# A change to a kernel

A Trainium2 kernel in raw Bass. Each change is traced through the code before it is run; then its result is given, and at the end why.

## The inputs

From the reference program:

~~~python
D_MODEL = 1024
BATCH = 1
SEQ = 256
DEPTH = 4
CTX_LEN = 256
GRID_W = 64
N_MIXERS = 3
WIDTH = D_MODEL
POOL_WINDOWS = (2, 4, 8, 16)
N_POOL_GROUPS = 4
POOL_GROUP = WIDTH // N_POOL_GROUPS
HEAD_DIM = 64
N_HEADS = WIDTH // HEAD_DIM
WIN_ROWS_MAX = 8
WIN_COLS = 16
CONV_WIDTH = 3
EPS = 1e-6
N_POOL_LAYERS = (DEPTH + 2) // 3
N_NA_LAYERS = (DEPTH + 1) // 3
N_CONV_LAYERS = DEPTH // 3
DEPTH_2 = 2
CHUNK = 64
D_HEAD = 64
QBLOCK = 128
ROPE_THETA = 10000.0
A_HEADS = 4
A_DV = 2 * D_HEAD
B_HEADS = 8
B_LOOKBACK = 8
B_BAND = (B_LOOKBACK + 1) * CHUNK
B_MAX_REL = 256
B_REL_SIZE = CHUNK + B_MAX_REL
C_HEADS = 4
C_DV = 2 * D_HEAD
N_BRANCH = 3
D_FF = 2816
A_QK = A_HEADS * 2 * D_HEAD
A_V = A_HEADS * A_DV
B_QKV = B_HEADS * D_HEAD
C_QK = C_HEADS * D_HEAD
C_V = C_HEADS * C_DV
SPLITS = (A_QK, A_QK, A_V, B_QKV, B_QKV, B_QKV, C_QK, C_QK, C_V, C_V, N_BRANCH * D_MODEL)
IN_COLS = sum(SPLITS)
_drawn_inputs = setup_inputs
def setup_inputs(seed=0):
    out = dict(first_inputs(seed))
    for name, value in second_inputs(seed + 1).items():
        if name != "x":
            out[name + "_2"] = value
    return out
def setup_inputs(seed=0):
    import zlib
    import numpy as np
    out = dict(_drawn_inputs(seed))
    spreads = {}
    factors = {'norm_g': 2.746,
     'na_rpb': 8.0,
     'conv_db': 8.0,
     'ffn1_norm_2': 3.905,
     'a_q_norm_2': 7.157,
     'a_k_norm_2': 6.998,
     'a_lambda_k1_2': 3.426,
     'a_subln_2': 13.165,
     'b_q_norm_2': 8.0,
     'b_k_norm_2': 8.0,
     'c_out_norm_2': 6.845,
     'ffn2_norm_2': 3.981,
     'b_rel_bias_2': 3.465}
    for name, (base, spread) in spreads.items():
        noise = np.random.default_rng([zlib.crc32(name.encode()), seed]).standard_normal(out[name].shape)
        drawn = base * np.exp(spread * noise) if base else spread * noise
        out[name] = __import__('jax').numpy.asarray(drawn.astype(out[name].dtype))
    for name, factor in factors.items():
        out[name] = (out[name] * factor).astype(out[name].dtype)
    return out
~~~

## The kernel

This version passes the check below. Parts that the changes do not touch are left out, as marked.

~~~python
from contextlib import ExitStack
import concourse.bass as bass
from concourse import mybir
F32 = mybir.dt.float32
F32R = mybir.dt.float32r
ALU = mybir.AluOpType
ACT = mybir.ActivationFunctionType
AX = mybir.AxisListType
P = 128
D = 1024
SEQ = 256
NT = SEQ // P
KC = D // P
EPS = 1e-6
DEPTH = 4
HD = 64
# ... lines 17 to 32 left out
ADA_ORDER = (0, 2, 1, 3) + tuple(range(4, DEPTH * ADA_COLS))
ADA_AT = {"p0_in": {5: 4, 7: 5, 9: 6, 11: 7, 13: 8, 15: 9},
          "na_in": {5: 10, 7: 11, 9: 12, 11: 13, 13: 14, 15: 15, 17: 16, 19: 17},
          "cv_in": {5: 18, 9: 19, 13: 20, 26: 21}, "p3_in": {5: 22, 11: 23}}
def ada_sent(stage, g):
    places = ADA_AT.get(stage, {})
# ... lines 39 to 42 left out
AQ, AK, AV, BQ, BK, BV, CQ, CK, CV, CG, GATES = 0, 512, 1024, 1536, 2048, 2560, 3072, 3328, 3584, 4096, 4608
# ... lines 44 to 53 left out
NA_UNITS = 16
# ... lines 55 to 69 left out
PLAN = [("p0_in", 16, 4), ("p0_grp", 2, 2), ("p0_out", 8, 2), ("na_in", 32, 8), ("na_out", 8, 2),
# ... lines 71 to 82 left out
def ada_of(stage, n):
    return {g - 4 * n: a for g, a in ADA_AT.get(stage, {}).items() if g // 4 == n}
class Signal:
    def __init__(self, sem, name, marks):
        self.sem, self.name, self.n, self.marks = sem, name, 0, marks
    def one(self, what):
        self.n += 1
        self.marks[self.name, what] = self.n
        return 1
    def count(self, what):
        return self.marks.get((self.name, what), 1)
def on(base, step, i):
    return base if i is None else i * step + base
def free(ap, dims, at=0):
# ... lines 97 to 102 stand in the diff
            return ctx.enter_context(nc.sbuf_tensor(name, shape, dt))
        def sem(name):
            return ctx.enter_context(nc.semaphore(name))
# ... lines 106 to 108 left out
        xt_hi = [sb("xt_hi", [P, KC, SEQ], F32R)]
        xt_lo = [sb("xt_lo", [P, KC, SEQ], F32R)]
# ... lines 111 to 115 left out
        pt = sb("pt", [P, 2048])
        ident = sb("ident", [P, P])
# ... lines 118 to 120 left out
        mods = sb("mods", [P, DEPTH * 24, 2])
        gains = sb("gains", [P, DEPTH, 2, KC])
        cond = sb("cond", [P, KC, 32])
# ... lines 124 to 133 left out
        xt_hi.append(nc.alloc_sbuf_tensor_at("xt_hi_ctx", [P, KC, SEQ], F32R, offset=where))
        xt_lo.append(nc.alloc_sbuf_tensor_at("xt_lo_ctx", [P, KC, SEQ], F32R, offset=where + KC * SEQ * 4))
        qk_hi = nc.alloc_sbuf_tensor_at("qk_hi", [P, 24, SEQ], F32R, offset=where)
        proj_r = nc.alloc_sbuf_tensor_at("proj_r", [P, NT * IN_COLS], F32R, offset=nc.lookup_mloc(proj).addr)
        ps = ctx.enter_context(nc.psum_tensor("ps", [P, 8, 512], F32))
        raw_in = [sem(f"raw_in{s}") for s in range(SLOTS)]
        ada_in = [[sem(f"ada_in{u}{k}") for k in range(4)] for u in range(2)]
        ada_used, ada_copied, ada_turned, ada_summed, ada_read = (
            sem(x) for x in ("ada_used", "ada_copied", "ada_turned", "ada_summed", "ada_read"))
        hi_done = sem("hi_done")
        lo_done = sem("lo_done")
        group_used = sem("group_used")
        acc_free = [sem("acc_free0"), sem("acc_free1")]
        param_in, x_in, ctx_in, const_in = sem("param_in"), sem("x_in"), sem("ctx_in"), sem("const_in")
        bias_in = [sem("bias_in0"), sem("bias_in1")]
        scratch_in, rel_in = sem("scratch_in"), sem("rel_in")
        bias_masked = sem("bias_masked")
# ... lines 151 to 156 stand in the diff
        def reads(b, i=None):
            return on(b // 2 + 2, 1, i)
# ... lines 159 to 162 left out
        def ada_slot(k, a):
            if ada_place(a):
                return proj[:, 8192 + k * 1024:8192 + (k + 1) * 1024]
            return (pt[:, 0:1024], pt[:, 1024:2048], bias[:, 2048:3072], free(proj[:, 0:1], [[1, 1024]], 14336))[k]
# ... lines 167 to 176 left out
        def na_out_bank(u):
            return 2 if u < NA_UNITS - 3 else 4
# ... lines 179 to 183 left out
        def turn_bank(key, t, u):
            if key == "p0":
# ... lines 186 to 191 left out
        def stage_before(stage):
            return PLAN[[p[0] for p in PLAN].index(stage) - 1][0]
        def hidden_buffer(j):
            return (1, 0, 1)[j // 4]
# ... lines 196 to 203 stand in the diff
            else:
                engine.wait_ge(pe_done, pe_s.count(("sum", stage, t, nb)))
# ... lines 206 to 220 left out
        def pj(col, n, width, t=None, at=0, p0=0, p1=P):
            base = proj[p0:p1, 0:1]
            if t is None:
                return free(base, [[width, NT], [1, n]], at + col)
            return free(base, [[1, n]], at + t * width + col)
        block = ctx.enter_context(nc.Block())
        @block.sync
        def _(sp):
# ... lines 229 to 237 left out
            def ada_weights(a):
                v = I["ada_w"][ADA_ORDER[a] // ADA_COLS].rearrange("(c p) n -> p c n", p=P)
                for k in range(4):
                    before = a - 2 if a <= ADA_FIRST else a - 1
                    if before >= 0:
                        sp.wait_ge(ada_used, 4 * before + k + 1)
# ... lines 244 to 246 left out
            def load_bias(hp):
                for h, t, rq in ((h, t, rq) for h in range(2) for t in range(NT) for rq in range(2)):
                    src = bass.AP(na_rows.tensor, (2 * hp + h) * RPB_HEAD + (7 - 2 * t - rq) * RPB_C + 15,
# ... lines 250 to 252 left out
            def narrow(w, blocks, nw, stage=None, prev=None, order=None):
                v = w.rearrange("(c p) n -> p c n", p=P)
                def groups(n0, n, i=None):
                    for j in range(n * 4):
                        b = on(n0 + j // 4, 2, i)
                        c = (j % 4) * 2
                        send(v[:, c:c + 2, bass.ds(b * nw, nw)], [[nw, 2], [1, nw]], i)
# ... lines 260 to 284 left out
            def wide(w, chunks):
                k = chunks // 8
                if k > 1:
                    with sp.Fori(0, k) as i:
                        for j in range(8):
                            send(w[bass.ds(i * 1024 + j * P, P), :], [[1, D]], i)
# ... lines 291 to 298 left out
            def tables_of(l, part):
                if part == 0:
                    for k, name in enumerate(("a_q_norm_2", "a_k_norm_2")):
                        send_table(head_gain[:, k, :], bass.AP(I[name].tensor, l * HD, [[0, P], [1, HD]]))
                    for k, name in enumerate(("b_q_norm_2", "b_k_norm_2")):
                        for p in (0, HD):
                            send_table(mix_cols[p:p + HD, k:k + 1], bass.AP(I[name].tensor, l * HD, [[1, HD], [1, 1]]))
# ... lines 306 to 395 left out
        def _(act):
            parts = [0]
            def split(n, i=None):
                for _ in range(n):
# ... lines 400 to 404 left out
                    act.activation(w_hi[:, g % SLOTS, :], raw[:, g % SLOTS, :],
                                   ACT.Copy).then_inc(hi_done, 1)
# ... lines 407 to 409 left out
            load(ident[:], I["ident"], param_in)
            for name, r, n in (("c", 0, 8), ("c_ctx", 8, 8), ("ffn1_norm_2", C_FFN1, 16), ("mix_norm_2", C_MIX, 16),
                               ("ffn2_norm_2", C_FFN2, 16), ("pool_scale", C_PSCALE, 16), ("conv_dw", C_DW, 24),
                               ("conv_db", C_DB, 8)):
                load(proj[r:r + n, 0:P], bass.AP(I[name].tensor, 0, [[P, n], [1, P]]), param_in)
            load(proj[0:96, P:2 * P], bass.AP(I["ada_b"].tensor, 0, [[P, 96], [1, P]]), param_in)
            load(proj[96:128, P:2 * P], bass.AP(I["norm_g"].tensor, 0, [[P, 32], [1, P]]), param_in)
            load(x_res[:], I["x"].rearrange("a (t p) d -> p (a t) d", p=P), x_in)
            act.wait_ge(dve_done, dve_s.count("cols"))
            act.activation(free(cond[:, 0:1, 0:1], [[1, 2], [32, KC]]), free(cols[:, 0:1], [[8, 2], [1, 8]], C_COND), ACT.Silu).then_inc(act_done, act_s.one("cond"))
# ... lines 420 to 438 left out
            def rows_normed(key, t):
                act.wait_ge(dve_done, dve_s.count(("rinv", key, t)))
                act.activation(pj(t * D, D, D, t=0), stream(t), ACT.Copy, scale=rstat[:, t:t + 1]).then_inc(act_done, act_s.one(("xn", key, t)))
# ... lines 442 to 444 left out
            def gained(key, t, u, l):
                n = KC // units_of(t)
                act.wait_ge(pe_done, pe_s.count(("tp", key, t, u)))
                for f in range(u * n, (u + 1) * n):
                    v = ps[:, turn_bank(key, t, u), (f % n) * P:(f % n + 1) * P]
                    last = act.activation(v, v, ACT.Identity, scale=gains[:, l, t // 2, f:f + 1],
                                          bias=mods[:, 24 * l + f, t // 2:t // 2 + 1])
                last.then_inc(act_done, act_s.one(("full", key, t, u)))
            def high_of_tile(key, t, prev=None, half=None, some=None, by_act=()):
                n = KC // units_of(t)
                for u in some or (range(units_of(t)) if half is None else units_of_half(t, half)):
# ... lines 456 to 460 left out
                    act.activation(xt_hi[t // 2][:, u * n:(u + 1) * n, (t % 2) * P:(t % 2 + 1) * P],
                                   ps[:, turn_bank(key, t, u), 0:n * P].rearrange("p (c n) -> p c n", c=n),
                                   ACT.Copy).then_inc(act_done, act_s.one(("xhi", key, t, u)))
            def high_of_normed(key, t, prev, gain, unit=None):
                for u in range(4) if unit is None else (unit,):
                    act.wait_ge(pe_done, pe_s.count(("tp", key, t, u)))
                    tile_free(prev, t)
                    for f in (2 * u, 2 * u + 1):
                        last = act.activation(xt_hi[0][:, f, t * P:(t + 1) * P], ps[:, turn_bank(key, t, u), (f % 2) * P:(f % 2 + 1) * P],
                                              ACT.Copy, scale=cols[:, gain + f:gain + f + 1])
                    last.then_inc(act_done, act_s.one(("xhi", key, t, u)))
            def after_gated(key, prev, tiles, k):
# ... lines 473 to 478 left out
                l = {"na": 1, "cv": 2, "p3": 3}[key]
# ... lines 480 to 502 left out
            def high_of_psum(key, s, n, slot0=0, last=None, first=0):
                for k in range(n):
                    act.wait_ge(pe_done, pe_s.count(("tp", key, s, k)))
                    if last is not None:
# ... lines 507 to 517 stand in the diff
                    if streams == 1 and n == 0:
                        split(1)
                        load(free(bias[:, 0:1], [[1, 2048]]), I["bands"], table_in)
                        load(free(qt[:, 0:1, 0:1], [[1, D]]), bass.AP(I["final_g"].tensor, 0, [[0, P], [1, D]]), final_gain_in)
# ... lines 522 to 524 left out
                    if n == 2 and streams > 1:
                        load(na_rows[:, 0:NA_HEADS * RPB_HEAD], bass.AP(I["na_rpb"].tensor, 0, [[0, GRID_W], [1, NA_HEADS * RPB_HEAD]]),
                             scratch_in)
                    if n >= 2:
                        act.wait_ge(group_used, g + 4 * n + 3 + 1)
                        for s in range(streams):
                            bk = 4 * s + 2 * ((b + n) % 2)
# ... lines 532 to 537 stand in the diff
                def high_of_z(s, k):
                    act.wait_ge(pe_done, pe_s.count(("tp", name + "z", s, k)))
                    act.wait_ge(group_used, end_of(name + "_grp") + 1)
                    for c in range(2):
                        f = 2 * k + c
                        last = act.activation(xt_hi[s][:, f, :], ps[:, 4 + k, c * SEQ:(c + 1) * SEQ], ACT.Copy,
                                              scale=cols[:, C_PSCALE + 8 * j + f:C_PSCALE + 8 * j + f + 1])
# ... lines 545 to 558 stand in the diff
            def na_high(k):
                act.wait_ge(pe_done, pe_s.count(("tp", "naq", 0, k)))
                act.activation(qk_hi[:, 2 * k:2 * k + 2, :], ps[:, NA_TURN_BANK[k], :].rearrange("p (c n) -> p c n", c=2),
                               ACT.Copy, scale=0.125 if k < 4 else 1.0).then_inc(act_done, act_s.one(("qk_hi", "na", k)))
            def na_z_high(k):
                act.wait_ge(dve_done, dve_s.count(("na_z", k)))
                act.wait_ge(group_used, end_of("na_in") + 1)
                act.activation(xt_hi[0][:, 2 * k:2 * k + 2, :], ps[:, NA_Z_BANK[k], :].rearrange("p (c n) -> p c n", c=2),
                               ACT.Copy).then_inc(act_done, act_s.one(("xhi", "naz", 0, k)))
# ... lines 568 to 572 left out
            def na_layer():
                for n in range(4):
                    split(4)
                for n in range(4):
                    split(1)
# ... lines 578 to 583 stand in the diff
                        if i >= 3:
                            act.wait_ge(pe_done, pe_s.count(("na_t", i - 3, 1)))
                        act.activation(na_rows_of(i, [[512, 2], [1, 256]], 256), ps[:, 4:6, 256:512],
                                       ACT.Copy).then_inc(act_done, act_s.one(("na_c", i)))
                    if 1 <= i <= NA_UNITS:
# ... lines 589 to 597 left out
                    if i == NA_UNITS:
                        na_z_high(0)
                    if i >= 2:
                        u = i - 2
                        act.wait_ge(pe_done, pe_s.count(("na_t", u, 1)))
                        if u >= 2:
                            act.wait_ge(pe_done, pe_s.count(("na_out", u - 2)))
                        act.activation(pt[:, (u % 2) * 1024 + 512:(u % 2) * 1024 + 1024], ps[:, 7, :],
                                       ACT.Copy).then_inc(act_done, act_s.one(("na_pt", u, 1)))
                        if i == NA_UNITS:
# ... lines 608 to 615 left out
                for t in range(NT):
                    for h in range(4):
                        v = pj(4 * D - SEQ + h * HD, HD, NA_COLS, t=t)
                        r = NA_INV + 24 + 4 * t + h
                        last = act.activation(v, v, ACT.Copy, scale=rstat[:, r:r + 1])
                last.then_inc(act_done, act_s.one(("na_g", 3)))
# ... lines 622 to 628 stand in the diff
                    act.wait_ge(pe_done, pe_s.count(("tp", "cvz", 0, k)))
                    act.wait_ge(dve_done, dve_s.count("cv_pad"))
                    act.activation(free(proj[:, 0:1], [[ZT_ROW, 2], [1, SEQ]], ZT + 2 * k * ZT_ROW + 1),
                                   ps[:, CV_Z_BANK[k], :].rearrange("p (c n) -> p c n", c=2), ACT.Copy).then_inc(act_done, act_s.one(("zt", k)))
                def high_of_p(k):
                    act.wait_ge(dve_done, dve_s.count(("full", "cvp", 0, k)))
                    act.activation(xt_hi[1][:, 2 * k:2 * k + 2, :], ps[:, CV_P_BANK[k], :].rearrange("p (c n) -> p c n", c=2),
# ... lines 636 to 641 stand in the diff
                    if n == 7:
                        high_of_p(0)
                        high_of_p(1)
                        split(2)
                    if n in (5, 7):
# ... lines 647 to 653 stand in the diff
                split(1)
            def ffn(name, l):
                stage = f"{name}_in{l}"
                g, b = G0[stage], B0[stage]
                late = (name, l) == ("f1", 0)
                def pair(n, i=None, ahead=0):
                    split(4 - ahead, i)
                    act.wait_ge(group_used, on(g + 8 * n + 3 + 1, 8, i))
                    rows = pj(0, FF, FF)[:, :, bass.ds(on(n * 512, 512, i), 512)]
# ... lines 663 to 670 left out
                def high_of_hidden(j):
# ... lines 672 to 676 left out
                    act.activation(xt_hi[hidden_buffer(j)][:, 2 * (j % 4):2 * (j % 4) + 2, :], ps[:, 4 + j % 4, :].rearrange(
                        "p (c n) -> p c n", c=2), ACT.Copy).then_inc(act_done, act_s.one(("xhi", key, 0, j)))
# ... lines 679 to 700 left out
            def mix(l):
# ... lines 702 to 716 left out
                def turned(k):
                    act.wait_ge(pe_done, pe_s.count(("tp", f"q{l}", 0, k)))
                    chunk = MIX_TURNS[k][1]
                    act.activation(qt[:, chunk:chunk + 2, :], ps[:, 4 + k % 2, :].rearrange("p (c n) -> p c n", c=2),
                                   ACT.Copy, scale=0.125 if k >= 2 else 1.0).then_inc(act_done, act_s.one(("qt", l, k)))
# ... lines 722 to 732 left out
                def probabilities(i):
# ... lines 734 to 736 left out
                    act.activation(pt[:, (i % 2) * 768:(i % 2) * 768 + 384], ps[:, 6, 0:384],
                                   ACT.Copy).then_inc(act_done, act_s.one(("apt0", l, i)))
# ... lines 739 to 743 left out
                def y_high(br):
                    _, bank, hi, _ = MIX_Y[br]
                    for k in range(2):
                        act.wait_ge(pe_done, pe_s.count(("tp", f"y{br}{l}", 0, k)))
                        for c in range(2):
                            f = 2 * k + c
                            scale = mix_cols[:, 6:7] if br == 0 else mix_cols[:, 2 + f:3 + f]
                            last = act.activation(qk_hi[:, hi + f, :], ps[:, bank + k, c * SEQ:(c + 1) * SEQ], ACT.Copy, scale=scale)
                        last.then_inc(act_done, act_s.one(("xhi", f"y{br}{l}", 0, k)))
                def b_high(i):
                    act.wait_ge(pe_done, pe_s.count(("ao", l, i)))
                    act.activation(qk_hi[:, MIX_Y[1][2] + i - 4, :], ps[:, 7, 0:SEQ],
                                   ACT.Copy).then_inc(act_done, act_s.one(("xhi", f"y1{l}", 0, i - 4)))
# ... lines 757 to 802 left out
                for k in range(4):
                    act.wait_ge(pe_done, pe_s.count(("tp", f"m{l}", 0, k)))
                    act.wait_ge(group_used, end_of(stage) + 1)
                    act.activation(xt_hi[0][:, 2 * k:2 * k + 2, :], ps[:, MERGED_BANK[k], :].rearrange("p (c n) -> p c n", c=2),
                                   ACT.Copy).then_inc(act_done, act_s.one(("xhi", f"m{l}", 0, k)))
# ... lines 808 to 815 left out
                high_of_tile("p0", t, half=0)
# ... lines 817 to 820 left out
                high_of_tile("p0", t, half=0)
            split(2)
            for t in range(2 * NT):
                high_of_tile("p0", t, half=1)
# ... lines 825 to 886 left out
        def _(pe):
            held, turned = {}, set()
            def read_out(bank):
                if bank in held:
                    reader, what = held.pop(bank)
                    pe.wait_ge(reader.sem, reader.count(what))
# ... lines 893 to 903 left out
            def ada_products(a, bank):
                for k in range(4):
                    pe.wait_ge(ada_in[ada_place(a)][k], ada_loads(a))
                    for c in range(2):
                        m = 2 * k + c
                        p0 = (m % 4) * 32
                        last = pe.matmul(ps[p0:p0 + 32, bank, :], cond[:, m, :], ada_slot(k, a)[:, c * 512:(c + 1) * 512],
                                         start=m < 4, stop=m >= 4)
                    last.then_inc(ada_used, 1)
# ... lines 913 to 960 left out
            def one_block(b, g, nw, tiles, i=None, ada={}, after=None, ctx_key=None, between=None):
                pe.wait_ge(acc_free[(b - 2) % 2], reads(b - 2, i))
                for k in range(4):
                    if after is not None and k == (0 if len(tiles) > NT else 1):
                        pe.wait_ge(ada_read, after + 1)
                    s = weights(g + k, i)
                    bank = bank_of(b - 1, 3)
                    if k in ada:
                        if len(tiles) > NT:
                            pe.wait_ge(acc_free[(b - 1) % 2], reads(b - 1))
                        if min(ada) < k:
                            pe.wait_ge(ada_read, ada[k])
# ... lines 973 to 991 left out
            def turn_half(t, half):
                pe.wait_ge(dve_done, dve_s.count(("xn", "p0", t)))
                turn_units("p0", t, units_of_half(t, half))
            def start():
                def part(t, k):
                    s = weights(k) if t == 0 else k
                    if t < 2 or k % 2 == 0:
                        pe.wait_ge(dve_done, dve_s.count(("xt", "p0", t, k if t < 2 else k // 2)))
# ... lines 1000 to 1010 left out
                pe.wait_ge(ada_read, 2)
# ... lines 1012 to 1020 left out
                read_out(bank_of(0, 2))
# ... lines 1022 to 1024 left out
                read_out(bank_of(0, 3))
# ... lines 1026 to 1028 left out
                pe.wait_ge(ada_read, ADA_FIRST)
# ... lines 1030 to 1035 left out
                read_out(2)
                read_out(3)
            def blocks(stage, n, nw, key, tiles=(0, 1)):
                g, b = G0[stage], B0[stage]
                ada = [ada_of(stage, j) for j in range(n)]
                after = [max(ada[j].values(), default=None) for j in range(n)]
# ... lines 1042 to 1045 left out
                if len(tiles) > 2:
                    for bank in range(4, 8):
                        read_out(bank)
                one_block(b + 1, g + 4, nw, tiles, ada=ada[1])
                if n >= 6 and stage not in ADA_AT:
# ... lines 1051 to 1082 left out
            def turn(key, s, k, src, reader, first=0, bank=None):
                if bank is None:
                    bank = 4 + (k + first) % 4
                read_out(bank)
                for c in range(2):
                    for t in range(NT):
# ... lines 1089 to 1104 stand in the diff
                bi = B0[name + "_in"]
                if l:
                    pe.wait_ge(table_in, 16)
                    pe.wait_ge(ada_read, DEPTH * ADA_COLS)
                else:
                    pe.wait_ge(const_in, 64)
                    pe.wait_ge(ada_read, max(ADA_AT["p0_in"].values()) + 1)
                for s in range(streams):
                    for k in range(4):
                        bank = 4 + k
                        if streams > 1 and s == 0 and k in (0, 2):
                            pe.wait_ge(acc_free[(bi + 2 + k // 2) % 2], reads(bi + 2 + k // 2))
                        read_out(bank)
# ... lines 1118 to 1125 left out
                        held[bank] = (dve_s, ("xt", name + "d", s, k))
                g, b = G0[name + "_grp"], B0[name + "_grp"]
                for h in range(2):
                    s = weights(g + h)
                    pe.wait_ge(acc_free[(bi + 2 + h) % 2], reads(bi + 2 + h))
                    for t in tiles:
                        if t % 2 == 0:
                            pe.wait_ge(dve_done, dve_s.count(("xt", name + "d", t // 2, 2 * h + 1)))
                        if t == NT and h == 0:
                            for bank in range(4, 8):
                                read_out(bank)
# ... lines 1137 to 1143 left out
                    turn(name + "z", s, k, lambda t, c: pj((2 * k + c) * P, P, POOL_COLS, t=t, at=s * 2 * POOL_COLS),
                         (dve_s, ("xt", name + "z", s, k)))
# ... lines 1146 to 1152 stand in the diff
                go, bo = G0[name + "_out"], B0[name + "_out"]
                read_out(0)
                read_out(1)
# ... lines 1156 to 1165 left out
                for k in range(4):
                    out_group(k, (0, 1))
                    if streams > 1:
# ... lines 1169 to 1176 stand in the diff
                    for k in range(4):
                        out_group(k, (2, 3))
                last_chunks(name + "_out", name + "z", 4, 8, (2, 3, 0, 1)[-2 * streams:], lambda k: k, "na" if streams > 1 else "f10")
            def na_turn(k):
# ... lines 1181 to 1184 left out
                turn("naq", 0, k, src, (dve_s, ("qk_lo", "na", k)), bank=NA_TURN_BANK[k])
            def na_scores(u):
                hp, at = u // 2, (u % 2) * P
                read_out(4)
                read_out(5)
# ... lines 1190 to 1197 left out
                held[4] = held[5] = (dve_s, ("na_l", u))
            def na_turned(u):
                for c in range(2):
                    pe.wait_ge(act_done, act_s.count(("na_e", u, c)))
                    read_out(6 + c)
                    for k in range(4):
                        last = pe.transpose(ps[:, 6 + c, k * P:(k + 1) * P], na_rows_of(u, [[1, P]], c * 512 + k * P), ident[:])
                    last.then_inc(pe_done, pe_s.one(("na_t", u, c)))
                    held[6 + c] = ((act_s if c else dve_s), ("na_pt", u, c))
            def na_values(u):
# ... lines 1208 to 1210 left out
                read_out(bank)
                for k in range(4):
                    for c in range(2):
# ... lines 1214 to 1219 left out
                        last = pe.matmul(ps[c * HD:(c + 1) * HD, bank, 0:P], v, pt[:, o:o + P], start=k == 0, stop=k == 3)
                last.then_inc(pe_done, pe_s.one(("na_out", u)))
                held[bank] = (dve_s, ("na_o", u))
            def na_layer():
                g, b = G0["na_in"], B0["na_in"]
                first_block("na_in", 512, "na", turns={(1, 2): 2, (1, 3): 3})
                for j in range(1, 5):
                    one_block(b + j, g + 4 * j, 512, (0, 1, 2, 3), ada=ada_of("na_in", j),
                              after=max(ada_of("na_in", j - 1).values(), default=None), ctx_key="na" if j == 1 else None)
# ... lines 1229 to 1235 left out
                pe.wait_ge(ada_read, max(ADA_AT["na_in"].values()) + 1)
# ... lines 1237 to 1246 left out
                def out_group(k):
                    if k == 0:
                        for n in (6, 7):
                            pe.wait_ge(acc_free[(b + n) % 2], reads(b + n))
                        read_out(2)
                        read_out(3)
                    go, bo = G0["na_out"], B0["na_out"]
# ... lines 1254 to 1261 left out
                def turn_gate(k):
                    reader = dve_s if k < 3 else act_s
                    pe.wait_ge(reader.sem, reader.count(("na_g", k)))
# ... lines 1265 to 1273 left out
                for i in range(NA_UNITS + 2):
                    if i < NA_UNITS:
                        if i == 0:
                            for k in (0, 4, 8):
                                pe.wait_ge(dve_done, dve_s.count(("qk_lo", "na", k)))
                        if i % 4 == 0 and i:
                            k = i // 4
                            for n in (k, 4 + k, 8 + k):
                                pe.wait_ge(dve_done, dve_s.count(("qk_lo", "na", n)))
# ... lines 1283 to 1285 left out
                    if i == NA_UNITS:
# ... lines 1287 to 1290 left out
                    if i == NA_UNITS + 1:
# ... lines 1292 to 1300 left out
                out_group(1)
                na_values(NA_UNITS - 1)
                out_group(2)
# ... lines 1304 to 1310 stand in the diff
                def block(n):
                    one_block(b + n, g + 4 * n, 512, (0, 1), ada=ada_of("cv_in", n),
                              after=max(ada_of("cv_in", n - 1).values(), default=None), between=between.get(n))
# ... lines 1314 to 1317 left out
                    pe.wait_ge(dve_done, dve_s.count(("cv_p", k // 2)))
                    turn("cvp", 0, k, lambda t, c: pj((2 * k + c) * P, P, NA_COLS, t=t), (dve_s, ("xt", "cvp", 0, k)), bank=CV_P_BANK[k])
                between = {2: lambda: (turn_z(0), turn_z(1)), 4: lambda: (turn_z(2), turn_z(3)), 7: lambda: (turn_p(0), turn_p(1))}
# ... lines 1321 to 1327 stand in the diff
                for k in range(4):
                    s = weights(go + k)
                    if k % 2 == 0:
# ... lines 1331 to 1339 left out
                last_chunks("cv_out", "cvp", 4, 8, (0, 1), lambda k: k, "p3", 1)
            def ffn(name, l):
                blocks(f"{name}_in{l}", 2 * FF_PAIRS, 512, f"{name}{l}")
                key, stage = f"{name}h{l}", f"{name}_down{l}"
                g, b = G0[stage], B0[stage]
                gi, bi = G0[f"{name}_in{l}"] + 8 * FF_PAIRS, B0[f"{name}_in{l}"] + 2 * FF_PAIRS
# ... lines 1346 to 1386 left out
            def mix(l):
# ... lines 1388 to 1406 left out
                def scores(i):
                    for k in {0: range(4), 4: range(4, 8), 8: (8, 9)}.get(i, ()):
                        reader = act_s if k < 4 else dve_s
                        pe.wait_ge(reader.sem, reader.count(("qt", l, k)))
                    read_out(4)
                    read_out(5)
# ... lines 1413 to 1424 left out
                    held[4] = held[5] = (dve_s, ("al", l, i))
                def probabilities(i):
                    pe.wait_ge(dve_done, dve_s.count(("aj", l, i)))
                    for c in range(1 if i < 4 else 2):
                        read_out(6 + c)
                        for k in range(3):
                            last = pe.transpose(ps[:, 6 + c, k * P:(k + 1) * P], mix_rows_of(i, [[1, P]], c, k * P), ident[:])
                        last.then_inc(pe_done, pe_s.one(("at", l, i, c)))
                        held[6 + c] = ((dve_s if c else act_s), (f"apt{c}", l, i))
                def values(i):
                    if i in (0, 4, 8):
                        n = {0: 4, 4: 5, 8: 7}[i]
                        pe.wait_ge(acc_free[(b + n) % 2], reads(b + n))
                    if i < MIX_SOFT:
                        pe.wait_ge(act_done, act_s.count(("apt0", l, i)))
                        if i >= 4:
                            pe.wait_ge(dve_done, dve_s.count(("apt1", l, i)))
                    else:
                        pe.wait_ge(dve_done, dve_s.count(("al", l, i)))
                    read_out(7)
                    if 4 <= i < MIX_SOFT:
                        for t in range(NT):
                            for kt in range(t + 1):
                                for c in range(2):
                                    e = (i % 2) * 768 + c * 384 + (t + kt) * P
                                    last = pe.matmul(ps[c * HD:(c + 1) * HD, 7, t * P:(t + 1) * P],
                                                     pj(BV + (2 * (i - 4) + c) * HD, HD, IN_COLS, t=kt), pt[:, e:e + P],
                                                     start=kt == 0, stop=kt == t)
                        last.then_inc(pe_done, pe_s.one(("ao", l, i)))
                        held[7] = (dve_s, ("xt", f"y1{l}", 0, i - 4))
                        return
                    for c in range(1 if i < 4 else 2):
                        col = AV + i * P if i < 4 else CV + (2 * (i - 8) + c) * P
                        for t in range(NT):
                            for kt in range(t + 1):
                                e = (i % 2) * 768 + c * 384 + (t + kt) * P
                                w = pt[:, e:e + P] if i < MIX_SOFT else full[:, e:e + P]
                                o = (c * 2 + t) * P
                                last = pe.matmul(ps[:, 7, o:o + P], w, pj(col, P, IN_COLS, t=kt), start=kt == 0, stop=kt == t)
                    last.then_inc(pe_done, pe_s.one(("ao", l, i)))
                    held[7] = (dve_s, ("aout", l, i))
                def turn_y(br):
                    col, ready = {0: (AQ, ("y", l, 0)), 2: (BQ, ("y", l, 2))}[br]
# ... lines 1468 to 1537 left out
            pe.transpose(ps[:, 4, 112:240], proj[:, P:2 * P], ident[:]).then_inc(pe_done, pe_s.one("cols"))
# ... lines 1539 to 1549 left out
        def _(dve):
# ... lines 1551 to 1561 left out
            def ada_copy(a, bank):
                dve.wait_ge(ada_used, 4 * a + 4)
                dve.tensor_copy(ada_rows, ps[:, bank, :]).then_inc(ada_copied, 1)
            def ada_sum(a, bank):
# ... lines 1566 to 1570 left out
                dve.tensor_tensor(mods[:, to:to + 4, 0:n], ada_sums[:, :, 0:n],
                                  free(cols[:, 0:1], [[1, 4], [0, n]], C_ADAB + to), ALU.add).then_inc(ada_read, 1)
            def ada_beside(stage, n):
                for a in ada_of(stage, n).values():
                    ada_block(a, bank_of(B0[stage] + n - 1, 3))
            def layer_gains(l):
                dve.wait_ge(ada_read, ADA_COLS * l + 4)
                for c in range(2 if l < 2 else 1):
                    dve.scalar_tensor_tensor(
                        out=gains[:, l, c, :], in0=mods[:, 24 * l + 8:24 * l + 16, c], scalar=1.0,
                        in1=cols[:, C_NORMG + 8 * l:C_NORMG + 8 * l + 8], op0=ALU.add, op1=ALU.mult).then_inc(dve_done, dve_s.one(("gains", l, c)))
                dve.wait_ge(dve_done, dve_s.count(("gains", l, 1 if l < 2 else 0)))
            def first_gains(half):
                dve.wait_ge(ada_read, 2 * half + 2)
                at = 4 * half
                for c in range(2):
                    dve.scalar_tensor_tensor(
                        out=gains[:, 0, c, at:at + 4], in0=mods[:, 8 + at:12 + at, c], scalar=1.0, in1=cols[:, C_NORMG + at:C_NORMG + at + 4],
# ... lines 1589 to 1604 left out
            def scaled_tile(key, t, scale, shift, half=None):
                n = KC // units_of(t)
# ... lines 1607 to 1616 left out
            def full_units(key, t, units, scale, shift):
                n = KC // units_of(t)
# ... lines 1619 to 1638 left out
            def modulated(l):
                return (lambda s, f: gains[:, l, s, f:f + 1]), (lambda s, f: mods[:, 24 * l + f, s:s + 1])
# ... lines 1641 to 1653 left out
            def bank_of(b, t):
                return 2 * (b % 2) + t % 2 + 4 * (t // 2)
# ... lines 1656 to 1662 stand in the diff
                dve.wait_ge(dve_done, dve_s.count(("gated", stage, t, nb)))
                r = stream(t)[:, nb * 512:(nb + 1) * 512]
# ... lines 1665 to 1678 left out
            def after_gated(key, prev, gate, tiles, how):
                for t in (2, 3, 0)[-(tiles - 1):]:
                    gated_sum(prev, gate, t, 0)
                    gated_sum(prev, gate, t, 1)
                    sum_of_squares(key, t)
                    root_inverted(key, t)
                gated_sum(prev, gate, 1, 0)
                scaled_tile(key, 0, *how, half=0)
                gated_sum(prev, gate, 1, 1)
# ... lines 1688 to 1712 left out
            def pool_layer(name, l, j, streams):
                g, b = G0[name + "_in"], B0[name + "_in"]
                for n in range(4):
                    ada_beside(name + "_in", n)
                    if n < 2:
                        dve.wait_ge(group_used, g + 4 * n + 3 + 1)
                        for s in range(streams):
                            last = dve.tensor_copy(pj(n * 512, 512, POOL_COLS, at=s * 2 * POOL_COLS), pair_of(b + n, s))
                        last.then_inc(acc_free[(b + n) % 2], 1)
                for s in range(streams):
                    low_of_psum(name + "d", s, 4)
                g2, b2 = G0[name + "_grp"], B0[name + "_grp"]
                for h in range(2):
                    dve.wait_ge(group_used, g2 + h + 1)
                    dve.wait_ge(acc_free[(b + 2 + h) % 2], reads(b + 2 + h))
                    for s in range(streams):
# ... lines 1729 to 1732 left out
                for s in range(streams):
# ... lines 1734 to 1742 left out
            def na_layer():
                g, b = G0["na_in"], B0["na_in"]
                for n in range(6):
                    ada_beside("na_in", n)
                    if n == 5:
                        for k in NA_EARLY:
                            low_of_qk("na", k, 0.125 if k < 4 else 1.0)
# ... lines 1750 to 1754 left out
                def values(u):
                    dve.wait_ge(pe_done, pe_s.count(("na_out", u)))
                    dve.tensor_copy(pj((u // 4) * SEQ + (u % 2) * P, P, NA_COLS, t=(u // 2) % 2),
                                    ps[:, na_out_bank(u), 0:P]).then_inc(dve_done, dve_s.one(("na_o", u)))
                def turned(u):
                    dve.wait_ge(pe_done, pe_s.count(("na_t", u, 0)))
                    if u >= 2:
                        dve.wait_ge(pe_done, pe_s.count(("na_out", u - 2)))
                    dve.tensor_copy(pt[:, (u % 2) * 1024:(u % 2) * 1024 + 512], ps[:, 6, :]).then_inc(dve_done, dve_s.one(("na_pt", u, 0)))
# ... lines 1764 to 1775 left out
                def gate_scaled(k):
# ... lines 1777 to 1779 left out
                    for t in range(NT):
                        o = 3 * D + k * SEQ + t * NA_COLS
                        gate = free(proj[:, 0:1], [[HD, 4], [1, HD]], o)
# ... lines 1783 to 1947 left out
            def mix(l):
# ... lines 1949 to 2070 left out
                def probabilities(i):
# ... lines 2072 to 2074 left out
                    dve.tensor_copy(pt[:, (i % 2) * 768 + 384:(i % 2) * 768 + 768], ps[:, 7, 0:384]).then_inc(dve_done, dve_s.one(("apt1", l, i)))
# ... lines 2076 to 2168 left out
            scaled_tile("p0", 0, *modulated(0), half=0)
            scaled_tile("p0", 1, *modulated(0), half=0)
# ... lines 2171 to 2175 left out
            low_of_tile("p0", 2, 0, 4)
            full_units("p0", 3, (0,), *modulated(0))
            ada_copy(3, 3)
            low_of_tile("p0", 3, 0, 4)
# ... lines 2180 to 2182 left out
                scaled_tile("p0", t, *modulated(0), half=1)
# ... lines 2184 to 2288 left out
~~~

## The check

Each version is built for the chip and then run in the instruction-level simulator with its race detector on. The run must end, and the outputs must be finite and agree with the reference within bounds. A version can fail by a data race, a semaphore race, a deadlock, NaN or inf, wrong values, a read of memory that it has not written, or a refusal by the build. The simulator fills memory that was never written with NaN and refuses most reads of bytes that still belong to an earlier tile.

## Change 1, to the kernel above

~~~diff
--- before.py
+++ after.py
@@ -97,6 +97,7 @@
     return bass.AP(ap.tensor, ap.offset + at, [list(ap.ap[0])] + [list(d) for d in dims])
 def program(nc, I, out, marks):
     na_rows = nc.dram_tensor("na_rows", (GRID_W, NA_ROW), F32, kind="Internal").ap()
+    gate_scratch = nc.dram_tensor("gate_scratch", (DEPTH, 2, D), F32, kind="Internal").ap()
     rel_rows = nc.dram_tensor("rel_rows", (LAYERS, P, REL_PITCH), F32, kind="Internal").ap()
     with ExitStack() as ctx:
         def sb(name, shape, dt=F32):
@@ -151,6 +152,7 @@
         table_in = sem("table_in")
         final_gain_in = sem("final_gain_in")
         decay_in = sem("decay_in")
+        gate_kept, gate_in = sem("gate_kept"), sem("gate_in")
         out_done = sem("out_done")
         pe_done, act_done, dve_done = sem("pe_done"), sem("act_done"), sem("dve_done")
         pe_s, act_s, dve_s = (Signal(x, n, marks) for x, n in ((pe_done, "pe"), (act_done, "act"), (dve_done, "dve")))
@@ -196,8 +198,8 @@
         def hidden_ready(engine, name, l, j):
             b = B0[f"{name}_in{l}"] + (2 * (j // 2) + 1 if j < 2 * FF_PAIRS else 2 * FF_PAIRS)
             engine.wait_ge(acc_free[b % 2], reads(b))
-        def gate_bank(key, s, nb):
-            return nb if key[0] == "p" and s == 0 else 4 + nb
+        def gates_in(key, s):
+            return 16 * (("p0", 0), ("p0", 1), ("na", 0), ("cv", 0), ("p3", 0)).index((key, s)) + 16
         def sum_made(engine, stage, t, nb):
             if t == 1 and nb == 1:
                 engine.wait_ge(group_used, end_of(stage) + 1)
@@ -507,11 +509,18 @@
                         act.wait_ge(group_used, last + 1)
                     act.activation(xt_hi[s][:, slot0 + 2 * k:slot0 + 2 * k + 2, :], ps[:, 4 + (k + first) % 4, :].rearrange(
                         "p (c n) -> p c n", c=2), ACT.Copy).then_inc(act_done, act_s.one(("xhi", key, s, k)))
-            def gate_rows(key, s=0):
-                for nb in range(2):
-                    act.wait_ge(pe_done, pe_s.count(("gate", key, s, nb)))
-                    o = s * 1024 + nb * 512
-                    act.activation(pt[:, o:o + 512], ps[:, gate_bank(key, s, nb), :], ACT.Copy).then_inc(act_done, act_s.one(("gate", key, s, nb)))
+            def gates_kept(l, streams=1):
+                act.wait_ge(ada_read, (6, 12, 18, 24)[l])
+                for s in range(streams):
+                    act.dma_start(bass.AP(gate_scratch.tensor, (2 * l + s) * D, [[1, P], [P, KC], [1, 1]]),
+                                  mods[:, 24 * l + 16:24 * l + 24, s:s + 1]).then_inc(gate_kept, 16)
+            def gate_rows(key, l, s=0):
+                act.wait_ge(gate_kept, gates_in(key, s))
+                if key == "na":
+                    act.wait_ge(pe_done, pe_s.count(("na_out", NA_UNITS - 2)))
+                else:
+                    act.wait_ge(ada_used, 4 * max(ADA_AT[key + "_in"].values()) + s + 1)
+                act.dma_start(pt[:, s * D:(s + 1) * D], bass.AP(gate_scratch.tensor, (2 * l + s) * D, [[0, P], [1, D]])).then_inc(gate_in, 16)
             def pool_layer(name, j, streams):
                 g, b = G0[name + "_in"], B0[name + "_in"]
                 for n in range(4):
@@ -532,6 +541,7 @@
                             ins = act.activation(pj(D + (n - 2) * 512, 512, POOL_COLS, at=s * 2 * POOL_COLS),
                                                  ps[:, bk:bk + 2, :], ACT.Silu)
                         ins.then_inc(acc_free[(b + n) % 2], 1)
+                gates_kept(3 * j, streams)
                 for s in range(streams):
                     high_of_psum(name + "d", s, 4, last=end_of(name + "_in"))
                 split(2)
@@ -545,14 +555,14 @@
                     last.then_inc(act_done, act_s.one(("xhi", name + "z", s, k)))
                 high_of_z(0, 0)
                 high_of_z(0, 1)
-                gate_rows(name, 0)
+                gate_rows(name, 3 * j, 0)
                 high_of_z(0, 2)
                 high_of_z(0, 3)
                 if streams > 1:
                     split(1)
                     for k in range(4):
                         high_of_z(1, k)
-                    gate_rows(name, 1)
+                    gate_rows(name, 3 * j, 1)
                     split(3)
                 else:
                     split(4)
@@ -578,6 +588,7 @@
                     if n < 3:
                         na_high(NA_EARLY[2 * n])
                         na_high(NA_EARLY[2 * n + 1])
+                gates_kept(1)
                 for i in range(NA_UNITS + 2):
                     if i < NA_UNITS:
                         act.wait_ge(pe_done, pe_s.count(("na_s", i)))
@@ -622,7 +633,7 @@
                 na_z_high(2)
                 na_z_high(3)
                 split(1)
-                gate_rows("na")
+                gate_rows("na", 1)
             def conv_layer():
                 g, b = G0["cv_in"], B0["cv_in"]
                 def turned_z(k):
@@ -636,6 +647,8 @@
                                    ACT.Copy).then_inc(act_done, act_s.one(("xhi", "cvp", 0, k)))
                 for n in range(8):
                     split(4)
+                    if n == 0:
+                        gates_kept(2)
                     if n in (2, 4):
                         turned_z(n - 2)
                         turned_z(n - 1)
@@ -647,7 +660,7 @@
                         act.wait_ge(group_used, g + 4 * n + 3 + 1)
                         act.activation(pj(CV_ORDER[n] * 512, 512, NA_COLS), ps[:, 2 * ((b + n) % 2):2 * ((b + n) % 2) + 2, :],
                                        ACT.Silu).then_inc(acc_free[(b + n) % 2], 1)
-                gate_rows("cv")
+                gate_rows("cv", 2)
                 split(1)
                 high_of_p(2)
                 high_of_p(3)
@@ -1089,16 +1102,6 @@
                         last = pe.transpose(ps[:, bank, c * SEQ + t * P:c * SEQ + (t + 1) * P], src(t, c), ident[:])
                 last.then_inc(pe_done, pe_s.one(("tp", key, s, k)))
                 held[bank] = reader
-            def gates(key, l, s=0):
-                for nb in range(2):
-                    bank = gate_bank(key, s, nb)
-                    read_out(bank)
-                    for c in range(4):
-                        col = mods[:, 24 * l + 16 + nb * 4 + c, s:s + 1]
-                        last = pe.matmul(ps[:, bank, c * P:(c + 1) * P], free(col, [[0, P]]), ident[:],
-                                         start=True, stop=True)
-                    last.then_inc(pe_done, pe_s.one(("gate", key, s, nb)))
-                    held[bank] = (act_s, ("gate", key, s, nb))
             def pool_layer(name, l, streams):
                 tiles = range(2 * streams)
                 blocks(name + "_in", 4, 512, name, tiles)
@@ -1146,7 +1149,6 @@
                 pe.wait_ge(acc_free[b % 2], reads(b))
                 turn_z(0, 0)
                 turn_z(0, 1)
-                gates(name, l)
                 pe.wait_ge(acc_free[(b + 1) % 2], reads(b + 1))
                 turn_z(0, 2)
                 turn_z(0, 3)
@@ -1169,8 +1171,6 @@
                         if k < 2:
                             turn_z(1, 2 * k)
                             turn_z(1, 2 * k + 1)
-                        if k == 2:
-                            gates(name, l, 1)
                 if streams > 1:
                     for bank in range(4, 8):
                         read_out(bank)
@@ -1304,7 +1304,6 @@
                 turn_gate(2)
                 turn_gate(3)
                 out_group(3)
-                gates("na", 1)
                 last_chunks("na_out", "naz", 4, 8, (0, 1), lambda k: k, "cv")
             def conv_layer():
                 g, b = G0["cv_in"], B0["cv_in"]
@@ -1321,7 +1320,6 @@
                 first_block("cv_in", 512, "cv")
                 for n in range(1, 8):
                     block(n)
-                gates("cv", 2)
                 go, bo = G0["cv_out"], B0["cv_out"]
                 for n in (6, 7):
                     pe.wait_ge(acc_free[(b + n) % 2], reads(b + n))
@@ -1656,7 +1654,7 @@
             def gated_sum(stage, key, t, nb):
                 sum_made(dve, stage, t, nb)
                 if t in (0, 2) and nb == 0:
-                    dve.wait_ge(act_done, act_s.count(("gate", key, t // 2, 1)))
+                    dve.wait_ge(gate_in, gates_in(key, t // 2))
                 v = ps[:, bank_of(B0[stage] + nb, t), :]
                 o = (t // 2) * 1024 + nb * 512
                 dve.tensor_tensor(v, v, pt[:, o:o + 512], ALU.mult).then_inc(dve_done, dve_s.one(("gated", stage, t, nb)))
~~~

### Trace

1. The hunks in order:
   - A DRAM tensor `gate_scratch` (4, 2, 1024) F32 is added.
   - Semaphores `gate_kept` and `gate_in` are added.
   - `gate_bank` becomes `gates_in`: p0/0 16, p0/1 32, na 48, cv 64, p3 80.
   - ScalarE `gate_rows`, which copied PSUM banks into `pt`, becomes `gates_kept` (DMA `mods` to DRAM, +16 on `gate_kept`) and a new `gate_rows` (DMA DRAM to `pt`, +16 on `gate_in`).
   - The pool layer calls `gates_kept(3 * j, streams)` after its input blocks, and `gate_rows` gets the layer index.
   - na calls `gates_kept(1)` before attention and `gate_rows("na", 1)` at the end. cv calls `gates_kept(2)` at n == 0 and `gate_rows("cv", 2)` after its blocks.
   - TensorE loses `gates` and its four call sites (banks 0, 1 or 4, 5).
   - VectorE `gated_sum` waits on `gate_in` instead of the ScalarE "gate" mark.

2. Addressing. The store walks `[[1, P], [P, KC], [1, 1]]` from `(2 * l + s) * D`, so partition p, column c lands at c·128 + p. The source `mods[:, 24 * l + 16:24 * l + 24, s:s + 1]` is [128, 8, 1], the same shape. The load `[[0, P], [1, D]]` gives every partition the 1024 values in order. The old code put column `16 + nb * 4 + c` at `nb*512 + c*128`, which is identical. The largest offset is l=3, s=0: 6144..7167 of 8192. Both ends are F32, and neither is PSUM, so each DMA is legal from ScalarE. Per engine the store has 1024/16 = 64 short runs plus completion, far under 65,535.

3. Are the gate columns written before the store? `ada_sum` attaches `ada_read` to the write of `mods[:, to:to + 4, 0:n]`. Each block is four columns, so 24 columns are six blocks, and `(6, 12, 18, 24)[l]` means all blocks of layers up to l. The reordering (0, 2, 1, 3) stays inside the first four. The schedule reaches a=9 in p0_in, 17 in na_in, 21 in cv_in and 23 in p3_in, which gives `ada_read` 10, 18, 22, 24. Each threshold is reachable at its call: 6 after p0_in's blocks, 12 after na_in's, 18 at cv's first block, 24 after p3_in's. No cycle appears here.

4. Is `pt` free when the load writes it?
   - p0: slots k=0 and k=1 of the ada weights are `pt[:, 0:1024]` and `pt[:, 1024:2048]`. The waits are 4·9+0+1 = 37 and 38, and `ada_products` increments after product k, so each slot's last reader has finished.
   - cv waits 4·21+1 = 85 and p3 waits 4·23+1 = 93, both for half 0 only.
   - na: units use `(u % 2) * 1024`, so u=14 is the last user of half 0. The wait is on `("na_out", NA_UNITS - 2)` = 14, and u=15 stays in half 1, outside the load.
   
   The next ada weights overwriting `pt` after the gates are read depends on lines 260 to 284, which are left out. The ada products at issue and the gate readers are unchanged by the diff.

5. Removed TensorE blocks and their waits. `gates(name, l)` took `read_out(0)` and `read_out(1)`; the printed `read_out(0)`, `read_out(1)` before the out product still pop whatever reader is held. The s=1 call took banks 4 and 5, and `for bank in range(4,8): read_out(bank)` follows it. In na and cv, banks 4 and 5 keep their earlier held reader until the next `read_out`. That is in `last_chunks`, whose body is left out. The two acc_free waits around the p0 call remain.

6. VectorE's wait no longer follows ScalarE's completion. Does `gated_sum` need that? Its PSUM operand is ordered by `sum_made`, and its `pt` operand by `gate_in`. The products being summed already waited for VectorE's `xt` marks on the TensorE side, and those follow ScalarE's `xhi` marks. Nothing printed needs the lost edge.

7. `gate_in` counts. For p0, `after_gated` runs `(2, 3, 0)`, so t=2 waits first for `gates_in(key, 1)` = 32, the sum of both p0 loads. The later t=0 wait for 16 is already covered. na (48), cv (64) and p3 (80) each have one load in flight, with earlier ones already consumed. This semaphore holds.

8. `gate_kept` counts by hand.
   - `gates_kept(0, 2)` in p0 runs s=0 and s=1 back to back on ScalarE's queue, with no wait between: two DMAs, each `.then_inc(gate_kept, 16)`, from 0 to 32.
   - ScalarE then runs `high_of_psum`, `split` and `high_of_z(0, 0)`, `high_of_z(0, 1)`. Their printed waits are `pe_done` and `group_used`, and none concerns `gate_kept`.
   - `gate_rows(name, 0, 0)` then does `act.wait_ge(gate_kept, gates_in("p0", 0))`, that is 16, with both DMAs possibly in flight.

9. Can 16 be reached without the s=0 store being complete? Both stores have 128 partitions and use 16 engines, each posting +1. Does issuing both from one queue order them? The Trainium skill's DMA page says completion is not FIFO per issuing engine, and that two in-flight DMAs sharing a semaphore let the later one's early increments fill the earlier one's count. For example, 10 from s=0 and 6 from s=1 meet 16 while six engines' shares of row s=0 have not landed. The dependent load would read unwritten parts of `gate_scratch[0, 0]`. The wait can be met by different increments, and no printed line closes it.

10. The later waits on `gate_kept`. p0 s=1 waits 32, the full total, before `gates_kept(1)` is issued. na waits 48, then `gates_kept(2)`; cv waits 64, then `gates_kept(3)`; p3 waits 80. The last three each have a single DMA outstanding and p0 s=1 takes the full total, so only the first wait is ambiguous.

11. Weighing. Addressing, `mods` readiness, `pt` reuse and `gate_in` stand. The one fault is the wait for 16 on `gate_kept` with 32 in flight. It is in the synchronization pattern itself, whatever the timing, so the detector should report it as a semaphore race at layer p0. The DRAM read of partly written rows is its consequence. Passing would require the simulator to treat two DMAs of one queue as completing in order. The forecast is a semaphore race.

Verdict before the run: it fails with a semaphore race (chance of passing: 21 in 100).

### Result

The version was refused by the build.

~~~text
ValueError: Your last dimension for gate_scratch ap.ap=[[1, 128], [128, 8]] isn't contiguous! This results in O(n) DMAs for 1 element each. Fix or silence with `dma_start(..., allow_slow_non_contiguous=True)` or `with nc.allow_non_contiguous_dma(reason=...)`, which add [1, 1] padding
  line 397, in program: @block.scalar
  line 844, in _: pool_layer("p0", 0, 2)
  line 544, in pool_layer: gates_kept(3 * j, streams)
  line 515, in gates_kept: act.dma_start(bass.AP(gate_scratch.tensor, (2 * l + s) * D, [[1, P], [P, KC], [1, 1]]),
~~~

## Trying a fix

The message refuses the store in `gates_kept`: with its closing `[1, 1]` dropped, `gate_scratch` is addressed by `[[1, 128], [128, 8]]`. Its last dimension steps 128 elements, so every run is one element. The new line `[[1, P], [P, KC], [1, 1]]` set this off; the `mods` side also steps, by 2. The load needs the present row order, so this repair keeps it while each store ends contiguously. One column per store gives `[[1, P], [1, 1]]`, 128 consecutive addresses, the form `tables_of` already uses; silencing would keep the fault. The eight stores add 128 per stream. Step 9's shared count must go too: p0 has to wait for both streams, 256. `gate_in` has p0's two loads likewise, so both waits take 32.

~~~diff
--- before.py
+++ after.py
@@ -199,6 +199,6 @@
             b = B0[f"{name}_in{l}"] + (2 * (j // 2) + 1 if j < 2 * FF_PAIRS else 2 * FF_PAIRS)
             engine.wait_ge(acc_free[b % 2], reads(b))
-        def gates_in(key, s):
-            return 16 * (("p0", 0), ("p0", 1), ("na", 0), ("cv", 0), ("p3", 0)).index((key, s)) + 16
+        def gates_in(key):
+            return 16 * (2 + ("p0", "na", "cv", "p3").index(key))
         def sum_made(engine, stage, t, nb):
             if t == 1 and nb == 1:
@@ -513,8 +513,9 @@
                 act.wait_ge(ada_read, (6, 12, 18, 24)[l])
                 for s in range(streams):
-                    act.dma_start(bass.AP(gate_scratch.tensor, (2 * l + s) * D, [[1, P], [P, KC], [1, 1]]),
-                                  mods[:, 24 * l + 16:24 * l + 24, s:s + 1]).then_inc(gate_kept, 16)
+                    for c in range(KC):
+                        act.dma_start(bass.AP(gate_scratch.tensor, (2 * l + s) * D + c * P, [[1, P], [1, 1]]),
+                                      mods[:, 24 * l + 16 + c, s:s + 1]).then_inc(gate_kept, 16)
             def gate_rows(key, l, s=0):
-                act.wait_ge(gate_kept, gates_in(key, s))
+                act.wait_ge(gate_kept, KC * gates_in(key))
                 if key == "na":
                     act.wait_ge(pe_done, pe_s.count(("na_out", NA_UNITS - 2)))
@@ -1655,5 +1656,5 @@
                 sum_made(dve, stage, t, nb)
                 if t in (0, 2) and nb == 0:
-                    dve.wait_ge(gate_in, gates_in(key, t // 2))
+                    dve.wait_ge(gate_in, gates_in(key))
                 v = ps[:, bank_of(B0[stage] + nb, t), :]
                 o = (t // 2) * 1024 + nb * 512
~~~

Each store now names 128 consecutive DRAM elements and one SBUF column. `gate_kept` totals 256, 384, 512 and 640, and each wait takes every store issued so far, so no partial count can pass it. p0's first sum already waited for 32 on `gate_in`. Remaining risks are a refusal of the one-column SBUF side, should `send_table` carry an exemption, and a left-out guard on `pt` or a PSUM bank that relied on the removed marks. A pass is somewhat likelier than not. Chance of passing: 60 in 100.

The patched version passed the check.

The run confirms that one-column stores build and that the combined version passes, though not on a chip. The build no longer refuses the store, and the shared wait is cured. Yet "silencing would keep the fault" misleads: each store still moves one SBUF element per partition, 1024 per stream, so the short moves remain, and as to them the patch only quiets the check. The p0 s=0 load now also waits for the s=1 stores. The `gate_in` hunk was not tested alone.

## Why change 1 failed

The rule is the message's own: in raw Bass, as in this kernel, a non-contiguous last dimension, here on the DRAM side, is refused unless one of the two permissions that it names is given, and a written unit dimension at the end does not count. The Trainium skill's DMA page gives the cost behind it: a strided last dimension lowers to one descriptor per element. Before the change the gates never went through DRAM: TensorE spread the `mods` columns into PSUM and ScalarE copied them to `pt`.

On a chip. The build refuses this version, so no program exists and nothing reaches a chip.

The trace in hindsight. Step 2 went wrong. It worked out the pattern and counted "1024/16 = 64 short runs plus completion", but tested that only against the 65,535 limit, the dtypes and the memories involved, and called each DMA legal. It never asked whether the builder accepts such a pattern without a permission. Its element order was right, and the patch keeps it. Step 11 repeated the error: it called the wait for 16 "the one fault" and forecast a semaphore race, where the build stopped first.

Steps 8 and 9 reason soundly about a second fault behind the refusal, which no run showed by itself. The patched version removes it by waiting for every store issued so far.

Step 7 holds for the printed order: t=2 waits for 32 before t=0 waits for 16, so both loads are already in. The patched version makes both waits 32 all the same.

To carry over. When a change adds a DMA, drop the size-1 dimensions from its DRAM access pattern and look at the step of the last one left. If it is larger than 1, in a raw Bass kernel like this one the builder refuses the call unless one of the two permissions that the message names covers it, even where a `[1, 1]` was written at the end. The step from partition to partition on the SBUF side is no such case: the patched one-column `mods` side was accepted.
